# A change to a kernel

A Trainium2 kernel in Tile for eight cores. Each change is traced through the code before it is run; then its result is given, and at the end why.

## The inputs

From the reference program:

~~~python
D_MODEL = 1024
BATCH = 1
SEQ = 1024
DEPTH = 1
N_BRANCH = 3
A_WIDTH = D_MODEL
A_GROUPS = 4
A_CHUNK = 128
B_HEADS = 8
B_HEAD_DIM = 64
B_WIDTH = B_HEADS * B_HEAD_DIM
Q_BLOCK = 128
C_HEADS = 8
C_HEAD_DIM = 64
C_WIDTH = C_HEADS * C_HEAD_DIM
C_DECAY_LORA = 64
C_AAA_LORA = 64
C_MV_LORA = 32
C_GATE_LORA = 128
C_GN_EPS = 64e-5
D_FF = ((8 * D_MODEL // 3 + 255) // 256) * 256
A_COLS = 2 * A_WIDTH
B_COLS = 3 * B_WIDTH + B_HEADS
C_COLS = 3 * C_WIDTH + C_DECAY_LORA + C_AAA_LORA + C_GATE_LORA
G_COLS = N_BRANCH * D_MODEL
IN_COLS = A_COLS + B_COLS + C_COLS + G_COLS
IN_SPLITS = (A_COLS, A_COLS + B_COLS, A_COLS + B_COLS + C_COLS)
B_SPLITS = (B_WIDTH, 2 * B_WIDTH, 3 * B_WIDTH)
C_SPLITS = (C_WIDTH, 2 * C_WIDTH, 3 * C_WIDTH, 3 * C_WIDTH + C_DECAY_LORA,
            3 * C_WIDTH + C_DECAY_LORA + C_AAA_LORA)
NORM_EPS = 1e-6
LN_EPS = 1e-5
kernel_name = 'hybrid_gated_gmlp_fox_rwkv7'
_first_inputs = setup_float32
_narrow_inputs = setup_float32
~~~

The reference program's inputs, by name, type and shape, before any split over the cores:

~~~text
x: bfloat16 [1, 1024, 1024]
norm_mix: bfloat16 [1, 1024]
w_in: bfloat16 [1, 1024, 8456]
gate_bias: bfloat16 [1, 3, 1024]
a_ln_g: bfloat16 [1, 1024]
a_ln_b: bfloat16 [1, 1024]
a_w_s: bfloat16 [1, 4, 128, 128]
a_b_s: bfloat16 [1, 4, 128]
b_f_bias: bfloat16 [1, 8]
c_mu: bfloat16 [1, 1792]
c_w0: bfloat16 [1, 512]
c_w_up: bfloat16 [1, 64, 512]
c_a0: bfloat16 [1, 512]
c_a_up: bfloat16 [1, 64, 512]
c_g_up: bfloat16 [1, 128, 512]
c_k_k: bfloat16 [1, 512]
c_k_a: bfloat16 [1, 512]
c_r_k: bfloat16 [1, 8, 64]
c_lnx_g: bfloat16 [1, 512]
c_lnx_b: bfloat16 [1, 512]
c_v0: bfloat16 [0, 512]
c_v_down: bfloat16 [0, 512, 32]
c_v_up: bfloat16 [0, 32, 512]
p_a: bfloat16 [1, 1024, 1024]
p_b: bfloat16 [1, 512, 1024]
p_c: bfloat16 [1, 512, 1024]
w_out: bfloat16 [1, 1024, 1024]
norm_ffn: bfloat16 [1, 1024]
w_gate_up: bfloat16 [1, 1024, 5632]
w_down: bfloat16 [1, 2816, 1024]
norm_final: bfloat16 [1024]
~~~

## The kernel

This version passes the check below. Parts that the changes do not touch are left out, as marked.

~~~python
import contextlib
import numpy as np
import ml_dtypes
import concourse.bass as bass
from concourse import mybir
BF = mybir.dt.bfloat16
F32 = mybir.dt.float32
AF = mybir.ActivationFunctionType
ALU = mybir.AluOpType
AX = ("core_a", "core_b", "hbm")
GRP = [list(range(8))]
B0, C0, G0 = 2048, 3592, 5384
EM05 = 0.6065306597126334
def input_shard_spec():
    d1 = (None, AX)
    return {
        "c_w0": d1, "c_a0": d1, "c_k_k": d1, "c_k_a": d1, "c_lnx_g": d1, "c_lnx_b": d1,
        "c_r_k": (None, AX, None), "b_f_bias": d1,
        "c_w_up": (None, None, AX), "c_a_up": (None, None, AX), "c_g_up": (None, None, AX),
    }
def _tables():
    p = np.arange(128)
    s = (p % 64)[:, None]
    t = np.arange(64)[None, :]
    q = np.arange(128)
    cols = {}
    cols["ident"] = np.eye(128)
    cols["bones"] = (q[:, None] // 64 == q[None, :] // 64)
    cols["cen"] = np.eye(128) - (q[:, None] // 64 == q[None, :] // 64) / 64.0
    cols["ones"] = np.ones((128, 128))
    cols["identh"] = (s == t)
    cols["mbc"] = np.concatenate([(s < t), (s <= t)], axis=1)
    cols["mbcn"] = -0.5 * np.concatenate([(s < t), (s <= t)], axis=1)
    cols["ml1"] = -0.5 * ((s // 2 == t // 2) & (s % 2 == 1) & (t % 2 == 0))
    for l in range(6):
        n = 1 << l
        cols["mt%d" % l] = ((t // n) % 2 == 1) & (s // (2 * n) == t // (2 * n)) & ((s // n) % 2 == 0)
    cols["mneg"] = np.where(q[None, :] > q[:, None], -1e30, 0.0)
    cols["mup"] = (q[:, None] <= q[None, :])
    off, arrs, o = {}, [], 0
    for k, v in cols.items():
        v = np.asarray(v, dtype=np.float32)
        off[k] = (o, v.shape[1])
        o += v.shape[1]
        arrs.append(v)
    return np.concatenate(arrs, axis=1).astype(ml_dtypes.bfloat16), off
def kernel(tc, ins, outs):
    nc = tc.nc
    V, S, G, T, DQ = nc.vector, nc.scalar, nc.gpsimd, nc.tensor, nc.sync
    tab, off = _tables()
    tabd = nc.inline_tensor(tab, name="ctab")
    NOSYNC = mybir.DependencyInfo(mybir.DependencyClass.NoSync, mybir.DependencyReason.DATA)
    SYNC = mybir.DependencyInfo(mybir.DependencyClass.Sync, mybir.DependencyReason.DATA)
    def act(out, in_, f, **kw):
        return S.activation(out, in_, f, **kw)
    def after(a, b):
        tc.add_manual_dep(a.ins, b.ins.name, NOSYNC, reason="table order")
    with contextlib.ExitStack() as es:
        cp = es.enter_context(tc.sbuf_pool(name="cp", bufs=1))
        pl = es.enter_context(tc.sbuf_pool(name="pl", bufs=1, side="right"))
        ps = es.enter_context(tc.psum_pool(name="ps", bufs=1))
        s1 = es.enter_context(contextlib.ExitStack())
        p1 = s1.enter_context(tc.sbuf_pool(name="p1", bufs=1))
        s0 = es.enter_context(contextlib.ExitStack())
        p0 = s0.enter_context(tc.sbuf_pool(name="p0", bufs=1, side="right"))
        pid = DQ.partition_id()
        def bank(dt=F32, tag="cr"):
            return ps.tile([128, 512 if dt == F32 else 1024], dt, tag=tag, name=tag, bufs={"cr": 3, "sb": 2, "fl": 1, "nt": 2}[tag])
        def fbank(dt=F32):
            return bank(dt, "fl")
        def nbank(dt=F32):
            return bank(dt, "nt")
        C = cp.tile([128, tab.shape[1]], BF, name="ctab_s")
        def cst(k):
            o, n = off[k]
            return C[:, o:o + n]
        def t1(n, w=512, dt=BF, tag=None, **kw):
            return p1.tile([128, w], dt, name=n, tag=tag or n, **kw)
        xo = cp.tile([128, 1024], BF, name="xo")
        rx_u = cp.tile([128, 8, 128], BF, name="rx_u")
        rx_v = cp.tile([128, 8, 128], BF, name="rx_v")
        rx_g = cp.tile([128, 8, 384], BF, name="rx_g")
        rx_yb = cp.tile([128, 8, 64], BF, name="rx_yb")
        rx_yc = cp.tile([64, 8, 128], BF, name="rx_yc")
        asT = cp.tile([128, 512], BF, name="asT")
        vec = cp.tile([128, 40], F32, name="vec")
        vom = cp.tile([128, 40], F32, name="vom")
        vhf = cp.tile([128, 40], F32, name="vhf")
        sc = cp.tile([128, 8], F32, name="sc")
        up = cp.tile([128, 8, 128], BF, name="up")
        vp = cp.tile([128, 8, 128], BF, name="vp")
        gp = cp.tile([128, 8, 384], BF, name="gp", tag="gp")
        payb = cp.tile([128, 8, 64], BF, name="payb")
        payc = cp.tile([64, 1024], BF, name="payc")
        xT = p0.tile([128, 8, 1024], BF, name="xT")
        Wlo = p0.tile([128, 8, 256], BF, name="Wlo")
        W5 = p0.tile([128, 8, 320], BF, name="W5")
        WU = p0.tile([128, 8, 706], BF, name="WU")
        wup = p1.tile([128, 64], BF, name="wup")
        gupw = p1.tile([128, 64], BF, name="gupw")
        stg = p1.tile([40, 128], BF, name="stg")
        fbt = p1.tile([128, 1], BF, name="fbt")
        fb32 = p1.tile([128, 1], F32, name="fb32")
        bsr = p1.tile([1, 512], BF, name="bsr")
        win = ins["w_in"][0].rearrange("(k p) n -> p k n", p=128)
        x = ins["x"][0]
        DQ.dma_start(out=C[:, 0:128], in_=tabd[:, 0:128])
        stga = p1.tile([10, 128], BF, name="stga")
        DQ.dma_start(out=stga[0:8, :], in_=ins["norm_mix"][0].rearrange("(k p) -> k p", p=128))
        DQ.dma_start(out=stga[8:10, :], in_=ins["c_mu"][0, 1536:1792].rearrange("(k p) -> k p", p=128))
        xtags = ["ar", "bmat", "kmat", "R1", "WZ"]
        xin = []
        for i in range(8):
            xin.append(p1.tile([128, 1024], BF, tag=xtags[i % 5], name="xin"))
        for i in range(4):
            DQ.dma_start(out=xin[i][:], in_=x[i * 128:(i + 1) * 128, :])
        DQ.dma_start(out=xo[:], in_=x[bass.ds(pid * 128, 128), :])
        for i in range(4, 8):
            xl = DQ.dma_start(out=xin[i][:], in_=x[i * 128:(i + 1) * 128, :])
        after(DQ.dma_start(out=Wlo[:], in_=win[:, :, C0 + 1536:C0 + 1792]), xl)
# ... lines 121 to 140 left out
        def rpow(dst, src, eps):
            G.tensor_scalar(out=dst, in0=src, scalar1=eps, scalar2=None, op0=ALU.add)
            G.tensor_tensor(out=dst, in0=dst, in1=mhalf, op=ALU.pow)
# ... lines 144 to 149 left out
        gm = cp.tile([128, 8], F32, name="gm")
        vn_ = ["kk", "w0", "a0", "ka", "lxg", "lxb", "rk", "mur", "muk", "muv"]
        ix = {n: 10 + i for i, n in enumerate(vn_)}
        def vc(n, t=vec):
            return t[:, ix[n]:ix[n] + 1]
        gffn = vec[:, 23:31]
        def sl(h):
            return slice(64 * h, 64 * h + 64)
        def cs(g):
            return slice(64 * g, 64 * g + 64)
        def v3(t, b=64):
            return t[:].rearrange("p (a b) -> p a b", b=b)
        xoT = p0.tile([128, 8, 128], BF, name="xoT")
        ssx = cp.tile([128, 24], F32, name="ssx")
# ... lines 164 to 167 left out
        e3 = p1.tile([128, 8, 65], BF, name="e3")
        G.memset(e3[:, :, 0:1], 1.0)
        wm = p1.tile([128, 512], BF, name="wm", tag="vnat")
        V.memset(wm[:], 0.0)
        xh = {}
        def sq_a(i):
            j = p1.tile([128, 1024], BF, tag="prT", name="sqa", bufs=2)
            act(j[:], xs[i][:], AF.Square, accum_out=ssx[:, i:i + 1])
        def sq_v(i):
            j = p1.tile([128, 1024], BF, tag="pr", name="sqv", bufs=2)
            V.scalar_tensor_tensor(out=j[:], in0=xs[i][:], scalar=1.0, in1=xs[i][:], op0=ALU.mult, op1=ALU.mult, accum_out=ssx[:, i:i + 1])
        def rstd(a, b):
            act(ssx[:, 9 + a:9 + b], ssx[:, a:b], AF.Ln, bias=eps6)
            act(ssx[:, 9 + a:9 + b], ssx[:, 9 + a:9 + b], AF.Exp, scale=-0.5)
        def scale(i, e=None):
            xh[i] = p1.tile([128, 1024], BF, tag="F%d" % (i % 4 + 1), name="xh")
            (e or V).tensor_scalar(out=xh[i][:], in0=xs[i][:], scalar1=ssx[:, 9 + i:10 + i], scalar2=None, op0=ALU.mult)
        pts = {}
        def trans(i, h, c):
            if h not in pts:
                pts[h] = [bank(BF, "sb"), bank(BF, "sb"), nbank(BF), nbank(BF)] if h == 0 else [bank(BF), bank(BF), bank(BF), fbank(BF)]
            for k in range(8):
                o = (k % 2) * 512 + c * 128
                T.transpose(pts[h][k // 2][:, o:o + 128], xh[i][:, k * 128:(k + 1) * 128], idt)
        def evac(h, k, e):
            src = pts[h][k // 2][:, (k % 2) * 512:(k % 2) * 512 + 512]
            dst = xT[:, k, h * 512:h * 512 + 512]
            if e == "a":
                act(dst, src, AF.Copy, scale=gm[:, k:k + 1])
            else:
                V.tensor_scalar(out=dst, in0=src, scalar1=gm[:, k:k + 1], scalar2=None, op0=ALU.mult)
        def hs_mm(j):
            p = bank()
            for k in range(8):
                for h in range(2):
                    T.matmul(p[sl(h), :], W5[:, k, j * 64:(j + 1) * 64], xT[:, k, h * 512:h * 512 + 512], start=(k == 0), stop=(k == 7))
            return p
        def hs_a(t, p, mu):
            act(t[:], p[:], AF.Copy, scale=vc(mu, vom))
        def hs_v(t, p, mu):
            V.scalar_tensor_tensor(out=t[:, 1:512], in0=p[:, 0:511], scalar=vc(mu), in1=t[:, 1:512], op0=ALU.mult, op1=ALU.add)
            V.scalar_tensor_tensor(out=t[64:128, 0:1], in0=p[0:64, 511:512], scalar=vc(mu)[0:64, :], in1=t[64:128, 0:1], op0=ALU.mult, op1=ALU.add)
        kT, rT, vT = t1("kT"), t1("rT"), t1("vT")
        kks, kkr, kkT = t1("kks"), t1("kkr"), t1("kkT")
        kn8 = p1.tile([128, 8], F32, name="kn8")
        rn8 = p1.tile([128, 8], BF, name="rn8")
        ld = t1("ld", dt=F32, tag="F2")
        cc_ = t1("cc_", dt=F32, tag="F3")
        ath, e2 = t1("ath"), t1("e2")
        eL = p1.tile([128, 8], F32, name="eL")
        fn = p1.tile([128, 8], F32, name="fn")
        fw = p1.tile([128, 40], F32, name="fw")
        fx = p1.tile([128, 8], F32, name="fx")
        kfb = p1.tile([128, 1], F32, name="kfb")
        ar = p1.tile([128, 8, 128], BF, name="ar", tag="ar")
        bT, kaT, kp, kf, bpos = t1("bT"), t1("kaT"), t1("kp"), t1("kf"), t1("bpos")
        lop = p1.tile([128, 2, 129], BF, name="lop")
        lall = p1.tile([128, 8, 258], BF, name="lall", tag="lall")
        qa = p1.tile([128, 1024], BF, name="qa")
        ka = p1.tile([128, 1024], BF, name="ka")
# ... lines 228 to 230 left out
        mupf = p1.tile([128, 256], F32, name="mupf")
        G.memset(mupf[:, 128:256], 1.0)
        BL = [p1.tile([128, 8, 64], BF, name="BL%d" % l) for l in range(1, 6)]
        idh = cst("identh")
        HG = [(h, g) for g in range(8) for h in range(2)]
        bmat = p1.tile([128, 8, 128], BF, name="bmat", tag="bmat")
        kmat = p1.tile([128, 8, 128], BF, name="kmat", tag="kmat")
        R1 = p1.tile([128, 8, 128], BF, name="R1", tag="R1")
        nat = {n: p1.tile([128, 8, 64], BF, name="nat" + n) for n in ("b", "k", "v")}
        bulk = []
        def ld_bulk(out, in_):
            d = DQ.dma_start(out=out, in_=in_)
            prev = bulk[0] if len(bulk) < 4 else bulk[-3]
            tc.add_manual_dep(d.ins, prev.ins.name, SYNC, reason="few loads in flight")
            bulk.append(d)
        def a2a(dst, src):
            with tc.collective(replica_groups=GRP, shared_outs=[dst], sems=1) as cc:
                (recv,) = cc.sems
                cc.remote_dma_broadcast_einops(dst, src, remote_sem=recv, rearrange="R p S f -> S p R f")
                cc.wait_inc(recv, 16, acquire=[dst])
        def m4(n):
            return cst(n)[:, None, :].to_broadcast([128, 4, 128])
        def mh(n):
            return cst(n)[:, None, :].to_broadcast([128, 4, 64])
        def cA(s):
            return slice(256 * s, 256 * s + 256)
        def gA(s):
            return slice(4 * s, 4 * s + 4)
        ET = mybir.EngineType
        wgu = ins["w_gate_up"][0].rearrange("(k p) n -> p k n", p=128)
        gus = []
        def load_gu(j, pool, tag):
            t = pool.tile([128, 8, 2, 512], BF, name="gu", tag=tag)
            w = 512 if j < 5 else 256
            for s_ in range(2):
                for k in range(0, 8, 4):
                    ld_bulk(t[:, k:k + 4, s_, 0:w], wgu[:, k:k + 4, 2816 * s_ + j * 512:2816 * s_ + j * 512 + w])
            gus.append(t)
        es.enter_context(tc.manual_schedule(engines={ET.PE, ET.Activation, ET.DVE, ET.Pool}))
        side, main = [], []
        turn = [0]
        def fill(us):
            while us > 0 and (side or main):
                turn[0] ^= 1
                q = side if side and (turn[0] or not main) else main
                try:
                    us -= next(q[0])
                except StopIteration:
                    q.pop(0)
        def drain(g):
            while g in side or g in main:
                q = side if g in side else main
                if q is main and side:
                    fill(0.01)
                    continue
                try:
                    next(q[0])
                except StopIteration:
                    q.pop(0)
        def natural():
            todo = []
            acc = [0.0]
            def tick(c):
                acc[0] += c
                if acc[0] > 0.36:
                    acc[0] = 0.0
                    if todo:
                        todo.pop(0)[1]()
                return c
            def flush(j):
                while todo and todo[0][0] <= j:
                    todo.pop(0)[1]()
            def gelu(j, dst, p, n, *extra):
                sqt = p1.tile([128, 4, 128], BF, name="gsq", bufs=2)
                tht = p1.tile([128, 4, 128], BF, name="gth", bufs=2)
                sq, th = sqt[:, 0:n, :], tht[:, 0:n, :]
                todo.append((j, lambda: act(sq, p, AF.Square, scale=0.044715 ** 0.5)))
                todo.append((j, lambda: [V.scalar_tensor_tensor(out=sq, in0=sq, scalar=1.0, in1=p, op0=ALU.add, op1=ALU.mult)] + [e() for e in extra]))
                todo.append((j, lambda: act(th, sq, AF.Tanh, scale=(2.0 / np.pi) ** 0.5)))
                todo.append((j, lambda: V.scalar_tensor_tensor(out=dst, in0=th, scalar=1.0, in1=p, op0=ALU.add, op1=ALU.mult)))
            j = 0
            for h in range(2):
                hs = slice(h * 512, h * 512 + 512)
                p = nbank()
                for k in range(8):
                    T.matmul(p[:], W5[:, k, 192:320], xT[:, k, hs], start=(k == 0), stop=(k == 7))
                    yield tick(0.264)
                def ev(p=p, hs=hs):
                    act(qa[0:64, hs], p[0:64, :], AF.Copy, scale=0.125)
                    act(ka[0:64, hs], p[64:128, :], AF.Copy)
                todo.append((j, ev))
                j += 1
            def ug(b, part=3):
                nonlocal j
                for h in range(2):
                    if not (part >> h) & 1:
                        continue
                    hs = slice(h * 512, h * 512 + 512)
                    flush(j - 2)
                    p = nbank()
                    for k in range(8):
                        T.matmul(p[:], WU[:, k, b * 128:(b + 1) * 128], xT[:, k, hs], start=(k == 0), stop=(k == 7))
                        yield tick(0.264)
                    if b == 0:
                        gelu(j, up[:, 4 * h:4 * h + 4, :], v3(p, 128), 4)
                        if h == 1:
                            todo.append((j, lambda: a2a(rx_u[:], up[:])))
                    else:
                        todo.append((j, lambda b=b, h=h, p=p: act(gp[:, 4 * h:4 * h + 4, (b - 1) * 128:b * 128], v3(p, 128), AF.Tanh, scale=0.5, bias=vhf[:, 19 + b:20 + b])))
                    j += 1
            yield from ug(1)
            vnat = p1.tile([128, 8, 64], BF, name="vnat", tag="vnat")
            box2.append(vnat)
            for q in range(4):
                flush(j - 2)
                p = nbank()
                pq = p[:, 0:386].rearrange("p (a b) -> p a b", b=193)
                for i in range(2):
                    t = q * 2 + i
                    for k in range(8):
                        T.matmul(pq[:, i, :], xT[:, k, t * 128:(t + 1) * 128], WU[:, k, 512:705], start=(k == 0), stop=(k == 7))
                        yield tick(0.1)
                gelu(j, vp[:, 2 * q:2 * q + 2, :], pq[:, :, 0:128], 2,
                     lambda q=q, pq=pq: act(vnat[:, q * 2:q * 2 + 2, :], pq[:, :, 128:192], AF.Copy),
                     lambda q=q, pq=pq: V.tensor_scalar(out=fn[:, 2 * q:2 * q + 2], in0=pq[:, :, 192], scalar1=fb32[:], scalar2=None, op0=ALU.add))
                if q == 3:
                    todo.append((j, lambda: a2a(rx_v[:], vp[:])))
                j += 1
            flush(j)
            nat2.append(ug)
            nat2.append(lambda: flush(j))
        nat2 = []
        def natural2():
            ug, fl_ = nat2
            yield from ug(0)
            for b in range(2):
                V.bn_stats(bst[:, b, :], rv[:, b * 512:b * 512 + 512])
                yield 0.3
            V.bn_aggr(mv[:, 0:2], bst[:].rearrange("p a b -> p (a b)"))
            rpow(mv[:, 3:4], mv[:, 1:2], 4e-5)
            yield from ug(2)
            yield from ug(3)
            fl_()
            a2a(rx_g[:], gp[:])
            s0.close()
            gup.append(es.enter_context(tc.sbuf_pool(name="gup", bufs=2, side="right", reuse_waits="tile")))
            load_gu(0, gup[0], "gu")
            load_gu(1, gup[0], "gu")
            yield from row_a1()
        gup, box2 = [], []
        def forget():
            act(mupf[:, 0:128], cst("mup"), AF.Copy)
            yield 0.3
            V.scalar_tensor_tensor(out=fw[:, 8:16], in0=fn[:], scalar=0.0, in1=fw[:, 0:8], op0=ALU.min, op1=ALU.subtract)
            V.tensor_tensor_scan(fx[:, 1:8], one1.to_broadcast([128, 7]), fw[:, 8:15], 0.0, op0=ALU.mult, op1=ALU.add)
            pc_ = fbank()
            T.matmul(pc_[:, 0:8], mupf[:, 0:128], fw[:, 8:16], start=True, stop=False)
            T.matmul(pc_[:, 0:8], mupf[:, 128:256], fx[:], start=False, stop=True)
            yield 0.3
            c3n = p1.tile([128, 8, 4], BF, name="c3n")
            V.tensor_scalar(out=fw[:, 16:24], in0=pc_[:, 0:8], scalar1=-1.0, scalar2=None, op0=ALU.mult)
            for i in range(3):
                V.tensor_copy(c3n[:, :, i], fw[:, 16:24])
                if i < 2:
                    V.tensor_tensor(out=fw[:, 16:24], in0=fw[:, 16:24], in1=c3n[:, :, i], op=ALU.subtract)
            yield 0.5
            for h in range(2):
                p = bank(F32, "sb")
                for i in range(4):
                    T.matmul(p[64:67, i * 128:(i + 1) * 128], c3n[:, 4 * h + i, 0:3], idt, start=True, stop=True)
                yield 0.3
                act(ka[64:67, h * 512:h * 512 + 512], p[64:67, :], AF.Copy)
        def attention():
            sts, prs, pbs, prTs, pos, ptps = {}, {}, {}, {}, {}, {}
            vnat = box2[0]
            for i in range(11):
                j = i - 3
                if i < 8:
                    nk = (i + 1) * 128
                    st = p1.tile([128, 8], F32, name="st", bufs=5)
                    sts[i] = st
                    pbs[i] = []
                    for b in range((nk + 511) // 512):
                        w = min(512, nk - b * 512)
                        p = bank(F32, "sb" if i % 2 or i < 4 else "cr")
                        lastb = (b + 1) * 512 >= nk
                        T.matmul(p[:, 0:w], qa[0:67, i * 128:(i + 1) * 128], ka[0:67, b * 512:b * 512 + w], start=True, stop=not lastb)
                        if lastb:
                            T.matmul(p[:, w - 128:w], idt, cst("mneg"), start=False, stop=True)
                        pbs[i].append((p, w))
                        yield 0.264
                    for b, (p, w) in enumerate(pbs[i]):
                        V.tensor_reduce(out=st[:, b:b + 1], in_=p[:, 0:w], axis=mybir.AxisListType.X, op=ALU.max, negate=True)
                    if len(pbs[i]) == 2:
                        V.tensor_tensor(out=st[:, 0:1], in0=st[:, 0:1], in1=st[:, 1:2], op=ALU.min)
                if 0 <= i - 2 < 8:
                    ptp = fbank(BF)
                    prj = prs.pop(i - 2)
                    for b in range(i - 1):
                        T.transpose(ptp[:, b * 128:(b + 1) * 128], prj[:, b * 128:(b + 1) * 128], idt)
                    yield 0.264
                if 0 <= i - 1 < 8:
                    pr = p1.tile([128, 1024], BF, name="pr", bufs=2)
                    prs[i - 1] = pr
                    for b, (p, w) in enumerate(pbs.pop(i - 1)):
                        act(pr[:, b * 512:b * 512 + w], p[:, 0:w], AF.Exp, bias=sts[i - 1][:, 0:1], accum_out=sts[i - 1][:, 3 + b:4 + b])
                if 0 <= i - 2 < 8:
                    prT = p1.tile([128, 1024], BF, name="prT", bufs=2)
                    prTs[i - 2] = prT
                    if i % 3:
                        act(prT[:, 0:(i - 1) * 128], ptp[:, 0:(i - 1) * 128], AF.Copy)
                    else:
                        V.tensor_copy(prT[:, 0:(i - 1) * 128], ptp[:, 0:(i - 1) * 128])
                yield 0.264
                if 0 <= j < 8:
                    po = bank() if j > 3 else fbank()
                    prT = prTs.pop(j)
                    for b in range(j + 1):
                        T.matmul(po[:, 0:64], prT[:, b * 128:(b + 1) * 128], vnat[:, b, :], start=(b == 0), stop=(b == j))
                    sj = sts.pop(j)
                    if j >= 4:
                        V.tensor_tensor(out=sj[:, 3:4], in0=sj[:, 3:4], in1=sj[:, 4:5], op=ALU.add)
                    V.reciprocal(sj[:, 5:6], sj[:, 3:4])
                    yield 0.264
                    act(payb[:, j, :], po[:, 0:64], AF.Copy, scale=sj[:, 5:6])
        nst, nst2, ast = natural(), natural2(), attention()
        main += [nst, nst2]
# ... lines 458 to 494 left out
        scale(6)
        pt = bank(BF, "sb")
        for k in range(8):
            T.transpose(pt[:, k * 128:(k + 1) * 128], xh[4][:, k * 128:(k + 1) * 128], idt)
# ... lines 499 to 508 left out
        scale(8)
        pl_ = bank(F32, "sb")
        for i in range(2):
            for k in range(8):
# ... lines 513 to 521 left out
        with tc.collective(replica_groups=GRP, shared_outs=[lall[:]], sems=1) as cc:
            (recv,) = cc.sems
            cc.remote_dma_broadcast_einops(lall[:], lop[:].rearrange("p a b -> p (a b)"), remote_sem=recv, repeat="R p f -> S p R f")
            cc.wait_inc(recv, 16, acquire=[lall[:]])
        pv = bank(BF, "sb")
        T.transpose(pv[:, 0:21], stg[0:21, :], idt[0:21, 0:21])
        fill(2.1)
        for k in range(8):
            evac(1, k, "a" if k % 2 else "v")
        S.preload_act_table_set("exp_and_others")
        V.tensor_copy(vec[:, 10:31], pv[:, 0:21])
# ... lines 533 to 536 left out
        vn = cp.tile([128, 1024], BF, name="vn")
        bst = cp.tile([128, 2, 6], F32, name="bst")
        rv = rx_v[:].rearrange("p a b -> p (a b)")
        mv = cp.tile([128, 4], F32, name="mv")
        gt = rx_g[:].rearrange("p r (a b) -> p (r a) b", b=128)
        mrg = cp.tile([128, 8, 128], BF, name="mrg")
        rowt = []
        def branch(br, yt, w, nk):
            for n in range(2):
# ... lines 546 to 556 left out
                else:
                    tmpm = cp.tile([128, 4, 128], BF, name="tmpm", bufs=2)
                    V.scalar_tensor_tensor(out=tmpm[:], in0=gsl, scalar=1.0, in1=v3(p, 128), op0=ALU.add, op1=ALU.mult)
                    V.tensor_tensor(out=(mrg if br == 2 else rowt[1])[:, ns, :], in0=mrg[:, ns, :], in1=tmpm[:], op=ALU.add)
        def row_a1():
            V.tensor_tensor(out=v3(asT, 128), in0=v3(asT, 128), in1=m4("mup"), op=ALU.mult)
            V.tensor_scalar(out=vn[:], in0=rv, scalar1=mv[:, 0:1], scalar2=mv[:, 3:4], op0=ALU.subtract, op1=ALU.mult)
            yield 0.3
            V.tensor_tensor(out=vn[:], in0=vn[:], in1=lng[:], op=ALU.mult)
            yield 0.3
            V.tensor_tensor(out=vn[:], in0=vn[:], in1=lnb[:], op=ALU.add)
            yield 0.3
            yaT = cp.tile([128, 8, 128], BF, name="yaT", tag="up")
            for b in range(2):
                p = nbank()
                for i in range(4):
                    k = b * 4 + i
                    gs = slice((k // 2) * 128, (k // 2) * 128 + 128)
                    T.matmul(p[:, i * 128:(i + 1) * 128], vn[:, k * 128:(k + 1) * 128], asT[:, gs], start=True, stop=False)
                    T.matmul(p[:, i * 128:(i + 1) * 128], cst("ones")[0:1, :], bsr[:, gs], start=False, stop=True)
                    yield 0.14
                V.scalar_tensor_tensor(out=yaT[:, b * 4:b * 4 + 4, :], in0=v3(p, 128), scalar=0.5, in1=rx_u[:, b * 4:b * 4 + 4, :], op0=ALU.mult, op1=ALU.mult)
            rowt.append(yaT)
        def row_a():
            yaT = rowt[0]
            yield from branch(0, yaT, pa_w, 8)
            load_gu(2, pl, "wa")
        def row_b():
            ycT = cp.tile([128, 4, 128], BF, name="ycT")
            V.tensor_copy(ycT[0:64, :, :], rx_yc[:, 0::2, :])
            act(ycT[64:128, :, :], rx_yc[:, 1::2, :], AF.Copy)
            yield from branch(2, ycT, pbc_w[:, 4:8, :], 4)
            rowt.append(cp.tile([128, 8, 128], BF, name="mT", tag="vp"))
        pk_ = hs_mm(0)
        hs_a(kT, pk_, "muk")
        bulk.append(V.tensor_tensor(out=la4[:, 1:8, :, 0], in0=la4[:, 1:8, :, 0], in1=la4[:, 0:7, :, 128], op=ALU.add))
        ld_bulk(WU[:, :, 128:512], win[:, :, bass.ds(pid * 384 + G0, 384)])
        ld_bulk(WU[:, :, 0:128], win[:, :, bass.ds(pid * 128, 128)])
        tr_ = DQ.dma_start_transpose(out=asT[:, None, :], in_=ins["a_w_s"][0].rearrange("g t s -> (g t) s"))
        tc.add_manual_dep(tr_.ins, bulk[0].ins.name, SYNC, reason="few loads in flight")
        pa_w = pl.tile([128, 8, 1024], BF, name="pa_w", tag="wa")
        pbc_w = pl.tile([128, 8, 1024], BF, name="pbc_w", tag="wbc")
        wo_w = pl.tile([128, 8, 1024], BF, name="wo_w", tag="wo")
# ... lines 600 to 602 left out
        lng = cp.tile([128, 1024], BF, name="lng")
        lnb = cp.tile([128, 1024], BF, name="lnb")
        nfin = cp.tile([128, 1024], BF, name="nfin")
# ... lines 606 to 608 left out
        l1v = lall[:].rearrange("p (h s q) c -> p h s q c", h=2, s=2)[:, :, :, :, 0:128]
        pa_, pw = fbank(), bank(F32, "sb")
        for h in range(2):
            T.matmul(pa_[sl(h), :], wup[64:128, :], l1[64:128, 4 * h:4 * h + 4, :], start=True, stop=True)
# ... lines 613 to 619 left out
        V.tensor_tensor(out=kks[:], in0=kkr[:], in1=kkr[:], op=ALU.mult)
        pkt, pk = bank(F32, "sb"), bank()
        for c in range(4):
            T.matmul(pkt[:, 2 * c:2 * c + 2], kks[:, c * 128:(c + 1) * 128], cst("bones")[:, 0::64], start=True, stop=True)
        fill(1.0)
        for s in range(2):
            act(ld[:, cA(s)], pw[:, cA(s)], AF.Tanh, scale=0.5, bias=vc("w0", vhf))
# ... lines 627 to 631 left out
        for s in range(2):
# ... lines 633 to 636 left out
            if s == 0:
                fill(0.5)
        for s in range(2):
            if s == 1:
# ... lines 641 to 654 left out
        hs_a(vT, pv_, "muv")
        fill(2.0)
        def chunkmm(lt, dst, mask, s):
            p = bank()
            for g in range(4):
                for h in range(2):
                    T.matmul(p[sl(h), g * 128:(g + 1) * 128], lt[sl(h), cs(s * 4 + g)], ar[sl(h), s * 4 + g, :], start=True, stop=True)
            V.tensor_tensor(out=dst[:, gA(s), :], in0=v3(p, 128), in1=m4(mask), op=ALU.mult)
        TT = p1.tile([128, 8, 64], BF, tag="TT", name="TT", bufs=2)
        Tm = p1.tile([128, 8, 64], BF, tag="Tm", name="Tm", bufs=2)
        for s in range(2):
# ... lines 666 to 674 left out
            G.tensor_tensor(out=BL[0][:, gA(s)], in0=bmat[:, gA(s), 0:64], in1=mh("mt1"), op=ALU.mult)
            fill(0.5)
        for l in range(2, 6):
            G.tensor_tensor(out=BL[l - 1][:], in0=bmat[:, :, 0:64], in1=cst("mt%d" % l)[:, None, :].to_broadcast([128, 8, 64]), op=ALU.mult)
        box = []
        def rside():
            l2t = p1.tile([128, 8, 128], BF, name="l2t", tag="F4")
            box.append(l2t)
            act(l2t[:], l2, AF.Tanh, scale=0.5)
            V.tensor_tensor(out=kaT[:], in0=kp[:], in1=e2[:], op=ALU.mult)
            hs_v(vT, pv_, "muv")
            for s_ in (1,):
                for (src, dst, sc_) in ((lambda h, g: ar[sl(h), g, 0:64], R1[:, :, 0:64], 1.0), (lambda h, g: bT[sl(h), cs(g)], nat["b"][:], -0.5)):
                    p = bank(BF, "sb")
                    for h, g in HG:
                        T.transpose(p[sl(h), cs(g)], src(h, g), idt[sl(h), sl(h)])
                    yield 0.27
                    act(dst, p[:, 0:512].rearrange("p (a b) -> p a b", b=64), AF.Copy, scale=sc_)
            vcT = t1("vcT", tag="vcT")
            pvc = bank(F32, "sb")
            T.matmul(pvc[:], cst("cen"), vT[:], start=True, stop=True)
            yield 0.27
            act(vcT[:], pvc[:], AF.Copy)
            yield 0.1
            for s in range(2):
                p = bank(F32, "sb")
                for g in range(4):
                    for h in range(2):
# ... lines 703 to 705 left out
            for (src, dst) in ((vcT, nat["v"]), (kaT, nat["k"])):
                p = bank(BF, "sb")
                for h, g in HG:
                    T.transpose(p[sl(h), cs(g)], src[sl(h), cs(g)], idt[sl(h), sl(h)])
                yield 0.27
                act(dst[:], p[:, 0:512].rearrange("p (a b) -> p a b", b=64), AF.Copy)
            p = bank(F32, "sb")
            for h, g in HG:
                T.matmul(p[sl(h), cs(g)], kmat[sl(h), g, 0:64], nat["v"][sl(h), g, :], start=True, stop=True)
            yield 0.27
            act(R1[:, :, 64:128], v3(p), AF.Copy)
        def rside2():
# ... lines 718 to 720 left out
            yield 0.27
            pb_ = bank(F32, "sb")
            T.matmul(pb_[:], cst("bones"), rkk[:], start=True, stop=True)
            yield 0.27
# ... lines 725 to 727 left out
            V.tensor_tensor(out=bon[:], in0=pb_[:], in1=vT[:], op=ALU.mult)
            pg = bank(F32, "sb")
            for h in range(2):
                T.matmul(pg[sl(h), :], gupw[:], l2t[:, 4 * h:4 * h + 4, :], start=True, stop=True)
            yield 0.27
            gT = t1("gT", tag="e2")
            box.append(gT)
            act(gT[:], pg[:], AF.Copy)
            yield 0.27
# ... lines 737 to 744 left out
        def half_mm(dst, lf, rf, q, first):
            for g in range(4):
                for h in range(2):
                    gg = q * 4 + g
                    T.matmul(dst[sl(h), cs(g)], lf[sl(h), gg, :], rf[sl(h), gg, :], start=first, stop=first or g == 3)
        def evq(q, dst, src):
            if q == 0:
                V.tensor_copy(dst, src)
            else:
                act(dst, src, AF.Copy)
        def pq4(p):
            return p[:, 0:256].rearrange("p (a b) -> p a b", b=64)
        for l in range(5):
            if l == 4:
# ... lines 759 to 764 left out
            X = p1.tile([128, 8, 64], BF, tag="X", name="X", bufs=2)
            TTn = p1.tile([128, 8, 64], BF, tag="TT", name="TT", bufs=2)
            Tn = p1.tile([128, 8, 64], BF, tag="Tm", name="Tm", bufs=2) if l < 4 else None
            for q in range(2):
# ... lines 769 to 771 left out
                half_mm(pX, BL[l], Tm, q, False)
                evq(q if l < 4 else 0, X[:, gA(q), :], pq4(pX))
            fill(1.5)
            if l < 4:
                for q in range(2):
# ... lines 777 to 779 left out
            for q in range(2):
                pT = bank()
                half_mm(pT, X, TT, q, True)
                evq(q if l < 4 else 0, TTn[:, gA(q), :], pq4(pT))
            fill(1.5)
            TT, Tm = TTn, Tn
        side.append(forget())
        side.append(ast)
        drain(rst)
        WZ = p1.tile([128, 8, 128], BF, name="WZ", tag="WZ")
        for gg in range(2):
            p = bank()
            for g in range(4):
                for h in range(2):
                    T.matmul(p[sl(h), g * 128:(g + 1) * 128], TT[sl(h), gg * 4 + g, :], R1[sl(h), gg * 4 + g, :], start=True, stop=True)
            evq(gg, WZ[:, gg * 4:gg * 4 + 4, :], v3(p, 128))
        fill(0.6)
        MT = p1.tile([128, 8, 64], BF, name="MT", tag="ath")
        QT = p1.tile([128, 8, 64], BF, name="QT", tag="kkT")
        Nx = p1.tile([128, 8, 128], F32, name="Nx", tag="lall")
        St = p1.tile([128, 8, 128], BF, name="St", tag="F1")
        Se = p1.tile([128, 64], BF, name="Se")
        G.memset(Nx[:, :, 64:128], 0.0)
        pM, pN, pQ = bank(), bank(), bank()
        for h in range(2):
            T.matmul(pM[sl(h), :], idt[sl(h), sl(h)], idh[sl(h), None, :].to_broadcast([64, 8, 64]), start=True, stop=False)
        for h, g in HG:
            T.matmul(pM[sl(h), cs(g)], WZ[sl(h), g, 0:64], nat["b"][sl(h), g, :], start=False, stop=(g == 7))
        act(MT[:], v3(pM), AF.Copy)
        for i, (h, g) in enumerate(HG):
            T.matmul(pN[sl(h), cs(g)], nat["k"][sl(h), g, :], nat["v"][sl(h), g, :], start=(i < 2), stop=False)
        for h, g in HG:
            T.matmul(pN[sl(h), cs(g)], nat["b"][sl(h), g, :], WZ[sl(h), g, 64:128], start=False, stop=(g == 7))
        V.tensor_tensor(out=Nx[:, :, 0:64], in0=v3(pN), in1=eL[:, :, None].to_broadcast([128, 8, 64]), op=ALU.mult)
        V.memset(St[:, 0, :], 0.0)
        V.tensor_copy(St[64:128, 0, 64:128], idh[64:128, :])
        for h in range(2):
            T.matmul(pQ[sl(h), :], idt[sl(h), sl(h)], ar[sl(h), :, 64:128], start=True, stop=False)
        for h, g in HG:
            T.matmul(pQ[sl(h), cs(g)], WZ[sl(h), g, 0:64], bmat[sl(h), g, 64:128], start=False, stop=(g == 7))
        act(QT[:], v3(pQ), AF.Copy)
        py = bank()
        for g in range(8):
            p = bank()
            for h in range(2):
                if g < 7 or h == 0:
                    T.matmul(p[sl(h), 0:128], MT[sl(h), g, :], St[sl(h), g, :], start=True, stop=True)
            if g < 7:
                V.scalar_tensor_tensor(out=St[:, g + 1, :], in0=p[:, 0:128], scalar=eL[:, g:g + 1], in1=Nx[:, g, :], op0=ALU.mult, op1=ALU.add)
            else:
                V.scalar_tensor_tensor(out=Se[64:128, :], in0=p[0:64, 0:64], scalar=eL[0:64, g:g + 1], in1=Nx[0:64, g, 0:64], op0=ALU.mult, op1=ALU.add)
            if g == 0:
                for i, (h, g_) in enumerate(HG):
                    T.matmul(py[sl(h), cs(g_)], nat["v"][sl(h), g_, :], kmat[sl(h), g_, 64:128], start=(i < 2), stop=False)
            elif g == 1:
                for i, (h, g_) in enumerate(HG):
                    T.matmul(py[sl(h), cs(g_)], WZ[sl(h), g_, 64:128], bmat[sl(h), g_, 64:128], start=False, stop=False)
            for h in range(2):
                T.matmul(py[sl(h), cs(g)], St[sl(h), g, 0:64], QT[sl(h), g, :], start=False, stop=(g == 7 and h == 0))
            fill(0.5)
        pz = bank()
        for g in range(8):
            T.matmul(pz[64:128, cs(g)], St[64:128, g, 64:128], QT[64:128, g, :], start=True, stop=True)
        Zt = t1("Zt", tag="vcT")
        act(Zt[64:128, :], pz[64:128, :], AF.Copy)
        T.matmul(py[64:128, :], Se[64:128, :], Zt[64:128, :], start=False, stop=True)
        fill(0.6)
        drain(rst2)
        gT = box[1]
        ysq = t1("ysq", tag="kks")
        act(ysq[:], py[:], AF.Square)
        pvt, pvv = bank(), bank()
        for c in range(4):
            T.matmul(pvt[:, 2 * c:2 * c + 2], ysq[:, c * 128:(c + 1) * 128], cst("bones")[:, 0::64], start=True, stop=True)
        yr8 = p1.tile([128, 8], BF, name="yr8")
        V.tensor_scalar(out=kn8[:], in0=pvt[:, 0:8], scalar1=1.0 / 64, scalar2=64e-5, op0=ALU.mult, op1=ALU.add)
        yd = t1("yd", tag="kf")
        V.tensor_tensor(out=yd[:], in0=py[:], in1=gT[:], op=ALU.mult)
        fill(1.0)
        for s in range(2):
            G.tensor_tensor(out=yr8[:, 4 * s:4 * s + 4], in0=kn8[:, 4 * s:4 * s + 4], in1=mhalf.to_broadcast([128, 4]), op=ALU.pow)
            for c in (2 * s, 2 * s + 1):
                for h in range(2):
                    T.matmul(pvv[sl(h), c * 128:(c + 1) * 128], yr8[:, 2 * c + h:2 * c + h + 1].to_broadcast([128, 64]), idt, start=True, stop=True)
            fill(1.0)
        V.tensor_tensor(out=yd[:], in0=yd[:], in1=pvv[:], op=ALU.mult)
        for h in range(2):
            V.tensor_tensor(out=payc[:, h * 512:h * 512 + 512], in0=yd[sl(h), :], in1=bon[sl(h), :], op=ALU.add)
        main.append(row_a())
        while side:
            fill(0.01)
        xs_ = [(rx_yc[:], payc[:].rearrange("p (s f) -> p s f", f=128)), (rx_yb[:], payb[:])]
        with tc.collective(replica_groups=GRP, shared_outs=[d_ for d_, _ in xs_], sems=2) as cc:
            for sm, (d_, s_) in zip(cc.sems, xs_):
                cc.remote_dma_broadcast_einops(d_, s_, remote_sem=sm, rearrange="R p S f -> S p R f")
            for sm, (d_, s_) in zip(cc.sems, xs_):
                cc.wait_inc(sm, 16, acquire=[d_])
        main.append(row_b())
        while side or main:
            fill(0.01)
        gup = gup[0]
        ybT = cp.tile([128, 4, 128], BF, name="ybT")
        ptb = nbank(BF)
        for k in range(4):
            T.transpose(ptb[:, k * 128:(k + 1) * 128], rx_yb[:, 2 * k:2 * k + 2, :].rearrange("p a b -> p (a b)"), idt)
        V.tensor_copy(ybT[:].rearrange("p a b -> p (a b)"), ptb[:, 0:512])
        for _ in branch(1, ybT, pbc_w[:, 0:4, :], 4):
            pass
        mT = rowt[1]
        s1.close()
        p2 = es.enter_context(tc.sbuf_pool(name="p2", bufs=1, reuse_waits="tile"))
        wd = p2.tile([128, 22, 1024], BF, name="wd")
        wdv = ins["w_down"][0].rearrange("(k p) n -> p k n", p=128)
        def load_wd(a, b):
            for k in range(a, b, 2):
                ld_bulk(wd[:, k:min(k + 2, b), :], wdv[:, k:min(k + 2, b), :])
        load_wd(0, 8)
        load_gu(3, pl, "wbc")
        x1 = p2.tile([128, 1024], F32, name="x1")
        ssq = p2.tile([128, 8], F32, name="ssq")
        junk = p2.tile([128, 1024], BF, name="junk")
        for n in range(2):
            ns = slice(n * 512, n * 512 + 512)
            p = bank()
            for k in range(8):
                T.matmul(p[:], mT[:, k, :], wo_w[:, k, ns], start=(k == 0), stop=(k == 7))
            V.scalar_tensor_tensor(out=x1[:, ns], in0=p[:], scalar=0.5, in1=xo[:, ns], op0=ALU.mult, op1=ALU.add)
            act(junk[:, ns], x1[:, ns], AF.Square, accum_out=ssq[:, n:n + 1])
        load_gu(4, pl, "wo")
        load_wd(8, 15)
        load_gu(5, gup, "gu")
        load_wd(15, 22)
        def rms(o):
            V.tensor_scalar(out=ssq[:, o + 2:o + 3], in0=ssq[:, o:o + 1], scalar1=ssq[:, o + 1:o + 2], scalar2=1.0 / 1024, op0=ALU.add, op1=ALU.mult)
            rpow(ssq[:, o + 3:o + 4], ssq[:, o + 2:o + 3], 1e-6)
            return ssq[:, o + 3:o + 4]
        r2 = rms(0)
        h2 = p2.tile([128, 1024], BF, name="h2")
        V.tensor_scalar(out=h2[:], in0=x1[:], scalar1=r2, scalar2=None, op0=ALU.mult)
        h2T = p2.tile([128, 8, 128], BF, name="h2T")
        for q in range(2):
# ... lines 921 to 923 left out
            if q == 0:
                V.tensor_tensor(out=h2T[:, 0:4, :], in0=p[:, 0:512].rearrange("p (a b) -> p a b", b=128),
                                in1=gffn[:, 0:4, None].to_broadcast([128, 4, 128]), op=ALU.mult)
            else:
                for k in range(4):
                    act(h2T[:, 4 + k, :], p[:, k * 128:(k + 1) * 128], AF.Copy, scale=gffn[:, 4 + k:5 + k])
        aT = cp.tile([128, 22, 128], BF, name="aT", tag="gp")
        for j in range(6):
            nb = 4 if j < 5 else 2
            w = nb * 128
            pg_, pu_ = bank(), bank()
# ... lines 935 to 938 left out
            sg = p2.tile([128, 512], BF, tag="sg", name="sg", bufs=2)
# ... lines 940 to 943 left out
        for n in range(2):
            ns = slice(n * 512, n * 512 + 512)
            for k in range(22):
                T.matmul(pd[n][:], aT[:, k, :], wd[:, k, ns], start=(k == 0), stop=(k == 21))
            for q in range(1 if n == 0 else 2):
                qs = slice(0, 512) if n == 0 else slice(512 + 256 * q, 768 + 256 * q)
                V.tensor_tensor(out=x1[:, qs], in0=pd[n][:, qs.start - 512 * n:qs.stop - 512 * n], in1=x1[:, qs], op=ALU.add)
                act(junk[:, qs], x1[:, qs], AF.Square, accum_out=ssq[:, 4 + n + q:5 + n + q])
# ... lines 952 to 958 left out
        ob = p2.tile([128, 1024], BF, name="ob")
        act(ob[:, 512:1024], x1[:, 512:1024], AF.Copy, scale=ssq[:, 7:8])
        V.tensor_scalar(out=ob[:, 0:512], in0=x1[:, 0:512], scalar1=ssq[:, 7:8], scalar2=None, op0=ALU.mult)
        every = pl.tile([128, 8, 1024], BF, name="every", tag="wa")
        dsts = []
        for c in range(4):
            dsts.append(every[:, :, c * 256:(c + 1) * 256])
        ov = outs[0][0].rearrange("(r p) f -> p r f", p=128)
        with tc.collective(replica_groups=GRP, shared_outs=dsts, sems=4) as cc:
# ... lines 968 to 974 left out
~~~

## The check

Each version is built for the chip and then run in the instruction-level simulator with its race detector on. The run must end, and the outputs must be finite and agree with the reference within bounds. A version can fail by a data race, a semaphore race, a deadlock, NaN or inf, wrong values, a read of memory that it has not written, or a refusal by the build. The simulator fills memory that was never written with NaN and refuses most reads of bytes that still belong to an earlier tile. Tile gives a tile its slot at its first write; tiles of one tag take their slots in the order in which the code first writes them, while other ready work may be reordered; a deadlock over slots is found when the kernel is built.

## Change 1, to the kernel above

~~~diff
--- before.py
+++ after.py
@@ -65,9 +65,9 @@
         p0 = s0.enter_context(tc.sbuf_pool(name="p0", bufs=1, side="right"))
         pid = DQ.partition_id()
         def bank(dt=F32, tag="cr"):
-            return ps.tile([128, 512 if dt == F32 else 1024], dt, tag=tag, name=tag, bufs={"cr": 3, "sb": 2, "fl": 1, "nt": 2}[tag])
+            return ps.tile([128, 512 if dt == F32 else 1024], dt, tag=tag, name=tag, bufs={"cr": 3, "sb": 2, "nt": 3}[tag])
         def fbank(dt=F32):
-            return bank(dt, "fl")
+            return bank(dt, "nt")
         def nbank(dt=F32):
             return bank(dt, "nt")
         C = cp.tile([128, tab.shape[1]], BF, name="ctab_s")
@@ -326,7 +326,7 @@
                     if not (part >> h) & 1:
                         continue
                     hs = slice(h * 512, h * 512 + 512)
-                    flush(j - 2)
+                    flush(j - 3)
                     p = nbank()
                     for k in range(8):
                         T.matmul(p[:], WU[:, k, b * 128:(b + 1) * 128], xT[:, k, hs], start=(k == 0), stop=(k == 7))
@@ -342,7 +342,7 @@
             vnat = p1.tile([128, 8, 64], BF, name="vnat", tag="vnat")
             box2.append(vnat)
             for q in range(4):
-                flush(j - 2)
+                flush(j - 3)
                 p = nbank()
                 pq = p[:, 0:386].rearrange("p (a b) -> p a b", b=193)
                 for i in range(2):
@@ -377,7 +377,7 @@
             load_gu(0, gup[0], "gu")
             load_gu(1, gup[0], "gu")
             yield from row_a1()
-        gup, box2 = [], []
+        gup, box2, normed = [], [], []
         def forget():
             act(mupf[:, 0:128], cst("mup"), AF.Copy)
             yield 0.3
@@ -405,6 +405,8 @@
             vnat = box2[0]
             for i in range(11):
                 j = i - 3
+                while i > 3 and not normed:
+                    yield 0.05
                 if i < 8:
                     nk = (i + 1) * 128
                     st = p1.tile([128, 8], F32, name="st", bufs=5)
@@ -836,7 +838,7 @@
                     T.matmul(py[sl(h), cs(g_)], WZ[sl(h), g_, 64:128], bmat[sl(h), g_, 64:128], start=False, stop=False)
             for h in range(2):
                 T.matmul(py[sl(h), cs(g)], St[sl(h), g, 0:64], QT[sl(h), g, :], start=False, stop=(g == 7 and h == 0))
-            fill(0.5)
+            fill(0.9)
         pz = bank()
         for g in range(8):
             T.matmul(pz[64:128, cs(g)], St[64:128, g, 64:128], QT[64:128, g, :], start=True, stop=True)
@@ -862,6 +864,7 @@
                 for h in range(2):
                     T.matmul(pvv[sl(h), c * 128:(c + 1) * 128], yr8[:, 2 * c + h:2 * c + h + 1].to_broadcast([128, 64]), idt, start=True, stop=True)
             fill(1.0)
+        normed.append(1)
         V.tensor_tensor(out=yd[:], in0=yd[:], in1=pvv[:], op=ALU.mult)
         for h in range(2):
             V.tensor_tensor(out=payc[:, h * 512:h * 512 + 512], in0=yd[sl(h), :], in1=bon[sl(h), :], op=ALU.add)
~~~

### Trace

1. The diff, hunk by hunk.
 - `bank`: PSUM tags go from cr 3, sb 2, fl 1, nt 2 to cr 3, sb 2, nt 3, and `fbank` now draws from "nt".
 - `ug` and the vnat loop in `natural`: `flush(j - 2)` becomes `flush(j - 3)`. This decides when pending readers of nt tiles are emitted.
 - `normed`, a Python list, is added beside `gup, box2`.
 - `attention`: `while i > 3 and not normed: yield 0.05` heads each trip.
 - Scan loop: `fill(0.5)` becomes `fill(0.9)`.
 - `normed.append(1)` comes after the `yr8` loop.

2. Banks. Before: 3+2+1+2 = 8. After: 3+2+3 = 8. A tile is 512 F32 or 1024 BF, 2048 bytes either way, one bank. The Trainium skill's PSUM page gives 8 banks of 2 KiB per partition, so the pool fits. The "nt" tag already held both dtypes, through `nbank(BF)` in `trans`. The dictionary has no "fl" left; does a printed line still pass it? Only `fbank` did, and it is changed.

3. Slot discipline. PE, Activation, DVE and Pool run in written order under `manual_schedule`. A new nt tile therefore cannot deadlock if, at its first write in code order, at most two other nt tiles still have accessors written later. That holds only if a tile takes any free slot. Could slots instead rotate strictly? `py = bank()` lives across the eight-trip scan while eight `p = bank()` of the same three-slot tag come and go. Strict rotation would hand py's slot to a `p` while py is still accumulating, so free slots are taken as they come. Counting live tiles is enough.

4. How many tiles can `natural` hold with the looser flush? `tick` pops one todo when acc exceeds 0.36.
 - Tiles of 8 ticks of 0.264 pop at ticks 2, 4, 6 and 8: four pops, ending with acc 0.
 - The first two tiles (j=0,1) and `ug(1)` (j=2,3) add one todo each, popped at the first pop of the next tile. At most two are live.
 - The vnat loop starts with acc 0 and one todo left from j=3. Its 16 ticks of 0.1 pop at ticks 4, 8, 12 and 16. At q=0 the leftover goes, then `gelu` adds four. At q=1 all four of q=0 go, the last at tick 16, and it is the last reader of q=0's tile. q=2 then starts with only q=1 live. q=3 adds four and the a2a, and `flush(j)` empties the list.
 - The flush with j-3 thus finds nothing that ticks had not already popped. At most two tiles are live.

5. `ug(0)` in `natural2`: h=0 (j=8) adds four; h=1 pops four, then adds four and the a2a of `up`. At `ug(2)` h=0 (j=10) the four gelu todos go by tick 8, the a2a stays, and one Tanh is added. At h=1 (j=11) the old `flush(9)` would emit the a2a at once. The new `flush(8)` does not, so tick 2 pops the a2a and tick 4 the Tanh of j=10. Live tiles: j=10 and j=11, two. The a2a into `rx_u` is emitted slightly later. Is it still ahead of its readers? `fl_()` runs before `a2a(rx_g[:], gp[:])` and before `row_a1`, which reads `rx_u` and gives `yaT` the tag "up". Order kept.

6. Former fl tiles, one at a time.
 - `pts[1]` has one nt tile and `pts[0]` two: three in all. The `fill(2.1)` before `evac(1, ...)` makes eight steps of 0.264, which is j=0 up to k=7 if `natural` starts there. The h=1 tile needs the second half of xT, evacuated only afterwards. With `pts[0]` evacuated into the first half before j=0 reads it, two tiles are live.
 - `pa_`: its reader is in lines left out. It held the only fl slot before, and the next fl user is `forget`. With two natural tiles that is three.
 - `pc_` in `forget`: read by the `fw[:, 16:24]` line after one yield. `side` runs its head generator to the end before the next, so attention does not overlap it. At most 1+2.
 - Attention: `ptp` is copied to `prT` before `po` is taken, and `po` is read by `act(payb[:, j, :], ...)` before the next trip's `ptp`. At most one, plus two natural tiles: three.
 - `row_a1`: one tile at a time, read directly after its four blocks. `branch` is partly left out; no printed line shows it holding more than its one `p`.
 Every new nt tile has a free slot in code order.

7. Accumulation in the merged banks. `T.matmul(pc_[:, 0:8], ..., start=True` and `po` with `start=(b == 0)` both open with a clear, as do the natural groups, so stale written-bits from an earlier tenant do not add. One tile owns a bank at a time, so no two groups of different tiles interleave in it. `ptp` is filled by transposes and read only over `0:(i-1)*128`, the written columns.

8. Can the spin loop hang the build? At i=4 attention yields 0.05 until `normed` is set.
 - `fill` ends because each spin subtracts 0.05.
 - `drain(rst2)` precedes `normed.append(1)`: if rst2 stood behind `ast` in `side`, `next(q[0])` would spin for ever. From `side.append(ast)` to `drain(rst2)` the text is printed and appends nothing to `side`, so an rst2 in `side` stands ahead of `ast`. If it is in `main`, `fill(0.01)` flips `turn` at each step and main advances. The insertion itself is left out, but neither place hangs.
 - `while side: fill(0.01)` comes after the append.

9. State held while spinning. After trips 0 to 3 the score tile of i=3 (one "sb" bank, nk=512) awaits its Exp; `ptp` and `po` of that trip are evacuated. The printed scan takes only "cr", and rst2, the other "sb" user, runs apart or with one sb slot left. `st` with bufs=5 holds at most four, `pr` two of two. Trips 4 and 6 take "cr" only after `normed`. The last cr tile, `pvv`, is read by `V.tensor_tensor(out=yd[:], in0=yd[:], in1=pvv[:]` before any fill. Trip 6 holds two cr tiles, and `po` for j=4 is taken in trip 7 after their Exp is written. At most three.

10. With `fill(0.9)` and cheap spins, `main` runs ahead during the scan, perhaps through `row_a1`. Does `s0.close()` move before a reader of p0? The printed `hs_mm` call and the Wlo load stand before the scan, and `ug(3)` precedes the close. `gup` is opened with `reuse_waits="tile"`, so its loads wait for old tenants. `row_a` is appended after, and `main` is sequential, so `rowt[0]` exists. DVE may stall in `bn_stats` on `rx_v`, but that collective is already written on every core, so no cycle arises. All `payb` writes stay ahead of the collective that sends `payb` because `while side` empties `ast` first.

11. Forecast. The riskiest new access is a former fl tile entering a tag that natural can occupy. The pop schedule keeps natural to two live tiles, and the code order of `ptp` and `po` keeps the others to one, so three slots suffice. The remaining doubt is the unseen placement of rst2 and the body of `branch`; nothing printed turns either into a fault. A pass is expected.

Verdict before the run: it passes the check (chance of passing: 83 in 100).

### Result

The version passed the check.

## Why change 1 passed

A near version deadlocked:

~~~text
concourse.bass_interp.DeadlockException: Deadlock detected!
Tile cr_1569 (needed by I-1571, InstMatmult from kernel.py::853) is waiting for a slot of tag 'cr' (without tag= or offset=, a tile's tag is its name) of pool 'ps' (bufs=3); all of that tag's slots are held by cr_1373, cr_1561, cr_1564.
If the tiles on a line above must be live at the same time, raise bufs= for their tag or give some of them another tag.
Core 0, ins I-1572, InstMatmult from kernel.py::853 deadlocked waiting for instruction I-1571, InstMatmult from kernel.py::853 to start in instruction I-1572
[cut]
~~~

From that version to this one:

~~~diff
--- before.py
+++ after.py
@@ -378,5 +378,5 @@
             load_gu(1, gup[0], "gu")
             yield from row_a1()
-        gup, box2 = [], []
+        gup, box2, normed = [], [], []
         def forget():
             act(mupf[:, 0:128], cst("mup"), AF.Copy)
@@ -406,4 +406,6 @@
             for i in range(11):
                 j = i - 3
+                while i > 3 and not normed:
+                    yield 0.05
                 if i < 8:
                     nk = (i + 1) * 128
@@ -863,4 +865,5 @@
                     T.matmul(pvv[sl(h), c * 128:(c + 1) * 128], yr8[:, 2 * c + h:2 * c + h + 1].to_broadcast([128, 64]), idt, start=True, stop=True)
             fill(1.0)
+        normed.append(1)
         V.tensor_tensor(out=yd[:], in0=yd[:], in1=pvv[:], op=ALU.mult)
         for h in range(2):
~~~

The tight place is the "cr" tag with its three slots. `py` stays live from the scan until `V.tensor_tensor(out=yd[:], in0=py[:], in1=gT[:]`, and `pvt` is written and read before that line, so the two hold two of the three slots; `pvv` is first written only after the last reads of both. Attention trip 4 has nk = 640 and draws two score tiles from "cr", because its tag is `"sb" if i % 2 or i < 4 else "cr"`.

The near version had no gate. Its message says a "cr" tile needed by a matmul waits while cr_1373, cr_1561 and cr_1564 hold every slot. Counting from the printed hunk headers, that matmul is the one into `pvt`; the holders are likely `py` and a pair of attention score tiles, which the message does not name. The `py` read into `yd` stands on DVE behind `kn8`, which reads `pvt`, so `py` cannot be freed first. Score tiles whose `V.tensor_reduce` is emitted only in a later `fill` stand behind `kn8` on DVE as well.

In this version `while i > 3 and not normed` keeps trip 4 from being emitted until `normed.append(1)`. That line stands after the last `pvv` matmul, and no `fill` stands between it and the read of `pvv`. Score tiles for "cr" are therefore first written after `py` and `pvt` have had their last reads emitted. The rule, that a tile needs a free slot of its tag at its first write, comes from the check's description and the message.

On a chip. No chip run of this version is shown, and a pass in the simulator leaves that open.

The trace in hindsight. Step 9 decided it with "Trips 4 and 6 take "cr" only after `normed`", though it did not add up the load: `py` and `pvt` need two slots at once, and trip 4 needs two more, four against three. Step 11 instead named the merged "nt" tag as the riskiest place.

One false count, in step 9: "`pr` two of two". While attention spins before trip 4, only the `pr` of trip 2 still awaits its transposes; that of trip 1 was transposed in trip 3, so one of two.

Step 6 (`pa_`, `branch`), step 8 (rst2's place), step 9 (rst2's "sb" use) and step 10 (the readers of `Wlo`, of which only the load is printed) rested on left-out lines. The pass settles that, in the simulator, none of these broke the build or run.

To carry over. When generator-interleaved work shares a PSUM tag with a main sequence, add up the tag's live tiles at each point where a `fill` may emit the other stream, including trips that take two tiles, and check that any gate opens only once the main tiles' last readers precede the next `fill`.
